# HGRN2 mixer: the level-0 score evacuation inside the head scan, and the interleaving of the last head's scan with the gate projection

A Trainium2 kernel in Tile, reviewed for correctness before it was run.

## The reference

~~~python
import math
import jax, jax.numpy as jnp
from jax import lax
import numpy as np
D_MODEL = 1024
BATCH = 1
SEQ = 512
DEPTH = 2
DEC_BATCH = 1
DEC_SEQ = 256
PAST_LEN = 128
N_MIXERS = 3
D_FF = 2816
NORM_EPS = 1e-6
HG_HEADS = 8
HG_KDIM = D_MODEL // HG_HEADS
HG_VDIM = D_MODEL // HG_HEADS
HG_CHUNK = 64
SW_HEADS = 16
SW_KV_HEADS = 4
SW_HEAD_DIM = D_MODEL // SW_HEADS
SW_WINDOW = 128
SW_BLOCK = 128
ROPE_THETA = 500000.0
ROPE_DIMS = SW_HEAD_DIM // 4
GRID_W = 64
NA_HEADS = 16
NA_HEAD_DIM = D_MODEL // NA_HEADS
NA_MAX_ROWS = 8
NA_COLS = 16
NA_QCOLS = 16
NA_KSPAN = NA_QCOLS + NA_COLS
N_LAYERS_A = len(range(0, DEPTH, N_MIXERS))
N_LAYERS_B = len(range(1, DEPTH, N_MIXERS))
N_LAYERS_C = len(range(2, DEPTH, N_MIXERS))
kernel_name = "hybrid_hgrn2_swa_natten_macaron_encoder"
F32 = jnp.float32
def rmsnorm(x, g):
    xf = x.astype(F32)
    y = xf * lax.rsqrt(jnp.mean(xf * xf, axis=-1, keepdims=True) + NORM_EPS)
    return (y * g.astype(F32)).astype(x.dtype)
def swiglu_ffn(x, w1, w2):
    gate, up = jnp.split(x @ w1, 2, axis=-1)
    return (jax.nn.silu(gate) * up) @ w2
def gla_chunk_scan(q, k, v, logf):
    B, T, H, K = q.shape
    V = v.shape[-1]
    C = HG_CHUNK
    N = T // C
    def to_chunks(a):
        return jnp.moveaxis(a.reshape(B, N, C, H, a.shape[-1]), 1, 0)
    qc, kc, vc, fc = to_chunks(q), to_chunks(k), to_chunks(v), to_chunks(logf)
    incl = jnp.asarray(np.tril(np.ones((C, C), dtype=bool)))
    def step(S, inp):
        qi, ki, vi, fi = inp
        qf, kf, vf = qi.astype(F32), ki.astype(F32), vi.astype(F32)
        b = jnp.cumsum(fi.astype(F32), axis=1)
        o_inter = jnp.einsum('bchk,bhkv->bchv', qf * jnp.exp(b), S)
        rel = b[:, :, None] - b[:, None, :]
        rel = jnp.where(incl[None, :, :, None, None], rel, -jnp.inf)
        A = jnp.einsum('bthk,btshk,bshk->bhts', qf, jnp.exp(rel), kf)
        o_intra = jnp.einsum('bhts,bshv->bthv', A, vf)
        b_end = b[:, -1]
        k_dec = kf * jnp.exp(b_end[:, None] - b)
        S_new = jnp.exp(b_end)[..., None] * S + jnp.einsum('bchk,bchv->bhkv', k_dec, vf)
        return S_new, (o_inter + o_intra).astype(v.dtype)
    S0 = jnp.zeros((B, H, K, V), F32)
    _, o = lax.scan(step, S0, (qc, kc, vc, fc))
    return jnp.moveaxis(o, 0, 1).reshape(B, T, H, V)
def hgrn2_mixer(x, w_in, w_o, g_norm, lb):
    B, T, _ = x.shape
    H, K, V = HG_HEADS, HG_KDIM, HG_VDIM
    q, i, g, f_fw, f_bw = jnp.split(x @ w_in, 5, axis=-1)
    q = q.reshape(B, T, H, K)
    i = i.reshape(B, T, H, V)
    def gates(fpre, lbd):
        lbd = lbd.astype(F32)
        f = lbd + (1.0 - lbd) * jax.nn.sigmoid(fpre.astype(F32))
        logf = jnp.log(f).reshape(B, T, H, K)
        k = (1.0 - f).reshape(B, T, H, K).astype(x.dtype)
        return k, logf
    k_f, logf_f = gates(f_fw, lb[0])
    k_b, logf_b = gates(f_bw, lb[1])
    o_fwd = gla_chunk_scan(q, k_f, i, logf_f)
    rev = lambda a: jnp.flip(a, axis=1)
    o_bwd = rev(gla_chunk_scan(rev(q), rev(k_b), rev(i), rev(logf_b)))
    o = (o_fwd + o_bwd).astype(F32)
    o = o * lax.rsqrt(jnp.mean(o * o, axis=-1, keepdims=True) + NORM_EPS)
    o = o * g_norm.astype(F32).reshape(H, V)
    o = o.reshape(B, T, H * V).astype(x.dtype) * jax.nn.silu(g)
    return o @ w_o
def rope_partial(x):
    T = x.shape[1]
    half = ROPE_DIMS // 2
    inv = jnp.exp(-jnp.arange(half, dtype=F32) * (2.0 / ROPE_DIMS) * math.log(ROPE_THETA))
    ang = jnp.arange(T, dtype=F32)[:, None] * inv[None, :]
    cos = jnp.cos(ang)[None, :, None, :]
    sin = jnp.sin(ang)[None, :, None, :]
    xr = x[..., :ROPE_DIMS].astype(F32)
    x1, x2 = xr[..., :half], xr[..., half:]
    rot = jnp.concatenate([x1 * cos - x2 * sin, x2 * cos + x1 * sin], axis=-1)
    return jnp.concatenate([rot.astype(x.dtype), x[..., ROPE_DIMS:]], axis=-1)
def window_gqa_mixer(x, w_qkv, w_o, sinks):
    B, T, _ = x.shape
    Hq, Hk, d = SW_HEADS, SW_KV_HEADS, SW_HEAD_DIM
    G = Hq // Hk
    L = SW_BLOCK
    nb = T // L
    q, k, v = jnp.split(x @ w_qkv, [Hq * d, Hq * d + Hk * d], axis=-1)
    q = rope_partial(q.reshape(B, T, Hq, d))
    k = rope_partial(k.reshape(B, T, Hk, d))
    v = v.reshape(B, T, Hk, d)
    pad = ((0, 0), (L, L), (0, 0), (0, 0))
    kb = jnp.pad(k, pad).reshape(B, nb + 2, L, Hk, d)
    vb = jnp.pad(v, pad).reshape(B, nb + 2, L, Hk, d)
    kband = jnp.concatenate([kb[:, :-2], kb[:, 1:-1], kb[:, 2:]], axis=2)
    vband = jnp.concatenate([vb[:, :-2], vb[:, 1:-1], vb[:, 2:]], axis=2)
    qb = q.reshape(B, nb, L, Hk, G, d)
    s = jnp.einsum('bnqhgd,bnkhd->bnhgqk', qb, kband).astype(F32) * (d ** -0.5)
    qpos = np.arange(nb)[:, None, None] * L + np.arange(L)[None, :, None]
    kpos = (np.arange(nb)[:, None, None] - 1) * L + np.arange(3 * L)[None, None, :]
    mask = (np.abs(kpos - qpos) <= SW_WINDOW) & (kpos >= 0) & (kpos < T)
    s = jnp.where(jnp.asarray(mask)[None, :, None, None], s, -jnp.inf)
    sink = sinks.astype(F32).reshape(Hk, G)[None, None, :, :, None, None]
    m = jnp.maximum(jnp.max(s, axis=-1, keepdims=True), sink)
    p = jnp.exp(s - m)
    denom = jnp.sum(p, axis=-1, keepdims=True) + jnp.exp(sink - m)
    o = jnp.einsum('bnhgqk,bnkhd->bnqhgd', (p / denom).astype(v.dtype), vband)
    return o.reshape(B, T, Hq * d) @ w_o
def neighbourhood_mixer(x, w_qkv, w_o, rpb):
    B, T, _ = x.shape
    H, d = NA_HEADS, NA_HEAD_DIM
    rows = T // GRID_W
    kr = min(NA_MAX_ROWS, rows)
    q, k, v = jnp.split(x @ w_qkv, 3, axis=-1)
    qg = q.reshape(B, rows, GRID_W, H, d)
    kg = k.reshape(B, rows, GRID_W, H, d)
    vg = v.reshape(B, rows, GRID_W, H, d)
    nqb = GRID_W // NA_QCOLS
    col_start = np.clip(np.arange(nqb) * NA_QCOLS - NA_COLS // 2, 0, GRID_W - NA_KSPAN)
    col_idx = col_start[:, None] + np.arange(NA_KSPAN)[None, :]
    qcol = np.arange(nqb)[:, None] * NA_QCOLS + np.arange(NA_QCOLS)[None, :]
    cs = np.clip(qcol - NA_COLS // 2, 0, GRID_W - NA_COLS)
    kcol = col_idx[:, None, :]
    col_valid = (kcol >= cs[..., None]) & (kcol < cs[..., None] + NA_COLS)
    dc = np.clip(kcol - qcol[..., None], -(NA_COLS - 1), NA_COLS - 1) + NA_COLS - 1
    bias_c = rpb.astype(F32)[:, :, dc]
    bias_c = jnp.where(jnp.asarray(col_valid)[None, None], bias_c, -jnp.inf)
    scale = d ** -0.5
    def row_block(r):
        rs = jnp.clip(r - kr // 2, 0, rows - kr)
        k_rows = lax.dynamic_slice_in_dim(kg, rs, kr, axis=1)
        v_rows = lax.dynamic_slice_in_dim(vg, rs, kr, axis=1)
        k_blk = k_rows[:, :, col_idx]
        v_blk = v_rows[:, :, col_idx]
        q_row = lax.dynamic_index_in_dim(qg, r, axis=1, keepdims=False)
        q_row = q_row.reshape(B, nqb, NA_QCOLS, H, d)
        s = jnp.einsum('bjqhd,bajchd->bhjqac', q_row, k_blk).astype(F32) * scale
        dr = rs + jnp.arange(kr) - r + NA_MAX_ROWS - 1
        bias = jnp.transpose(bias_c[:, dr], (0, 2, 3, 1, 4))
        s = s + bias[None]
        shp = s.shape
        p = jax.nn.softmax(s.reshape(shp[:4] + (kr * NA_KSPAN,)), axis=-1).reshape(shp)
        o = jnp.einsum('bhjqac,bajchd->bjqhd', p.astype(v.dtype), v_blk)
        return o.reshape(B, GRID_W, H * d)
    o = lax.map(row_block, jnp.arange(rows))
    o = jnp.moveaxis(o, 0, 1).reshape(B, T, H * d)
    return o @ w_o
def run_trunk(x, norm_g, final_norm_g, ffn_w1, ffn_w2, hg_w_in, hg_w_o, hg_g_norm, lb_all,
              sw_w_qkv, sw_w_o, sw_sinks, na_w_qkv, na_w_o, na_rpb):
    ia = ib = ic = 0
    for li in range(DEPTH):
        x = x + 0.5 * swiglu_ffn(rmsnorm(x, norm_g[li, 0]), ffn_w1[li, 0], ffn_w2[li, 0])
        h = rmsnorm(x, norm_g[li, 1])
        kind = li % N_MIXERS
        if kind == 0:
            mix = hgrn2_mixer(h, hg_w_in[ia], hg_w_o[ia], hg_g_norm[ia], lb_all[:, li])
            ia += 1
        elif kind == 1:
            mix = window_gqa_mixer(h, sw_w_qkv[ib], sw_w_o[ib], sw_sinks[ib])
            ib += 1
        else:
            mix = neighbourhood_mixer(h, na_w_qkv[ic], na_w_o[ic], na_rpb[ic])
            ic += 1
        x = x + mix
        x = x + 0.5 * swiglu_ffn(rmsnorm(x, norm_g[li, 2]), ffn_w1[li, 1], ffn_w2[li, 1])
    return rmsnorm(x, final_norm_g)
def setup_inputs(seed: int = 0) -> dict:
    key = jax.random.key(seed)
    ks = jax.random.split(key, 20)
    D = D_MODEL
    nrm = lambda k, shape, s: jax.random.normal(k, shape, F32) * s
    return {
        "x_prompt": nrm(ks[0], (BATCH, SEQ, D), 1.0),
        "x_sample": nrm(ks[1], (DEC_BATCH, DEC_SEQ, D), 1.0),
        "norm_g": 1.0 + nrm(ks[2], (DEPTH, 3, D), 0.02),
        "final_norm_g": 1.0 + nrm(ks[3], (D,), 0.02),
        "ffn_w1": nrm(ks[4], (DEPTH, 2, D, 2 * D_FF), D ** -0.5),
        "ffn_w2": nrm(ks[5], (DEPTH, 2, D_FF, D), D_FF ** -0.5),
        "hg_w_in": nrm(ks[6], (N_LAYERS_A, D, 5 * D), D ** -0.5),
        "hg_w_o": nrm(ks[7], (N_LAYERS_A, HG_HEADS * HG_VDIM, D), (HG_HEADS * HG_VDIM) ** -0.5),
        "hg_g_norm": 1.0 + nrm(ks[8], (N_LAYERS_A, HG_HEADS * HG_VDIM), 0.02),
        "hg_lb": nrm(ks[9], (2, DEPTH, HG_HEADS * HG_KDIM), 0.5),
        "sw_w_qkv": nrm(ks[10], (N_LAYERS_B, D, (SW_HEADS + 2 * SW_KV_HEADS) * SW_HEAD_DIM), D ** -0.5),
        "sw_w_o": nrm(ks[11], (N_LAYERS_B, SW_HEADS * SW_HEAD_DIM, D), (SW_HEADS * SW_HEAD_DIM) ** -0.5),
        "sw_sinks": nrm(ks[12], (N_LAYERS_B, SW_HEADS), 0.5),
        "na_w_qkv": nrm(ks[13], (N_LAYERS_C, D, 3 * NA_HEADS * NA_HEAD_DIM), D ** -0.5),
        "na_w_o": nrm(ks[14], (N_LAYERS_C, NA_HEADS * NA_HEAD_DIM, D), (NA_HEADS * NA_HEAD_DIM) ** -0.5),
        "na_rpb": nrm(ks[15], (N_LAYERS_C, NA_HEADS, 2 * NA_MAX_ROWS - 1, 2 * NA_COLS - 1), 0.1),
    }
def reference(x_prompt, x_sample, norm_g, final_norm_g, ffn_w1, ffn_w2, hg_w_in, hg_w_o,
              hg_g_norm, hg_lb, sw_w_qkv, sw_w_o, sw_sinks, na_w_qkv, na_w_o, na_rpb):
    lb_sm = jax.nn.softmax(hg_lb.astype(F32), axis=1)
    lb_all = jnp.cumsum(lb_sm, axis=1) - lb_sm[:, :1]
    y_prompt = run_trunk(x_prompt, norm_g, final_norm_g, ffn_w1, ffn_w2, hg_w_in, hg_w_o,
                         hg_g_norm, lb_all, sw_w_qkv, sw_w_o, sw_sinks, na_w_qkv, na_w_o, na_rpb)
    y_sample = run_trunk(x_sample, norm_g, final_norm_g, ffn_w1, ffn_w2, hg_w_in, hg_w_o,
                         hg_g_norm, lb_all, sw_w_qkv, sw_w_o, sw_sinks, na_w_qkv, na_w_o, na_rpb)
    return (y_prompt, y_sample)
_drawn_inputs = setup_inputs
def setup_inputs(seed=0):
    import zlib
    import numpy as np
    out = dict(_drawn_inputs(seed))
    spreads = {}
    factors = {'final_norm_g': 27.012,
     'hg_g_norm': 50.97,
     'sw_sinks': 200.0,
     'sw_w_qkv': 5.433,
     'sw_w_o': 5.441}
    for name, (base, spread) in spreads.items():
        noise = np.random.default_rng([zlib.crc32(name.encode()), seed]).standard_normal(out[name].shape)
        drawn = base * np.exp(spread * noise) if base else spread * noise
        out[name] = __import__('jax').numpy.asarray(drawn.astype(out[name].dtype))
    for name, factor in factors.items():
        out[name] = (out[name] * factor).astype(out[name].dtype)
    return out
~~~

## The kernel before

This version read memory that it had not written, or went out of bounds:

~~~text
RuntimeError: Attempt to read data for sbuf tensor hrs_5457 (id: 588) accessed memory that's uninitialized
~~~

Parts that the change does not touch are left out, as marked.

~~~python
import itertools
import math
from contextlib import ExitStack, nullcontext
import concourse.bass as bass
import concourse.tile as tile
from concourse import mybir
from concourse._compat import with_exitstack
F32 = mybir.dt.float32
F32R = mybir.dt.float32r
U8 = mybir.dt.uint8
AF = mybir.ActivationFunctionType
ALU = mybir.AluOpType
AX = mybir.AxisListType
P = 128
D = 1024
DFF = 2816
NC = D // P
NF = DFF // P
TA, TB = 512, 256
T = TA + TB
NBLK = T // P
EPS = 1e-6
HEADS = 8
LEVELS = 7
KV = 4
GQ = 4
HD = 64
RD = 16
NEG = -3.0e38
SEQS = ((0, TA), (TA, TB))
H = T // 2
HB = H // P
PLAIN = 2
GROUPS = (NF - PLAIN) // 4
WBUFS = 8
RAWBUFS = 4
SLOTS = 21
RING = 1024
PACKED = 1
UP = ("p1", "p7", "p2", "p5", "p4", "p6", "p3")
TOK = ("p1", "p2", "p7", "p6", "p5", "p4", "p3")
LEAD = ((0, 0), (0, 3), (0, 4), (1, 0))
DOWN = ("p1", "p2", "p5", "p4", "p7", "p6", "p3")
FACTOR = {"p1": "b00", "p2": "b10", "p3": "b11", "p4": "t4", "p5": "t1", "p6": "t2", "p7": "t3"}
class Trunk:
    def __init__(self, ctx, tc, consts):
        self.tc, self.nc = tc, tc.nc
        pool = lambda name, **kw: ctx.enter_context(tc.tile_pool(name=name, bufs=1, **kw))
# ... lines 49 to 63 left out
    def ps(self, n=512):
        t = self.pp.tile([P, 512], F32, tag="ps", name=self.name("ps"), bufs=8)
        return t[:, :n]
    def tmp(self, n, dt=F32):
        tag, bufs, size = ("tA", 8, TA) if n > TB else ("tB", 2, TB)
        t = self.tp.tile([P, size], dt, tag=tag, name=self.name(tag), bufs=bufs)
        return t[:, :n]
    def big(self, shape, dt=F32):
        return self.ap.tile(shape, dt, tag="big", name=self.name("big"), bufs=SLOTS)
    def stat(self, n, bufs=16):
        t = self.sp.tile([P, 8], F32, tag="stat", name=self.name("stat"), bufs=bufs)
        return t[:, :n]
    def xt(self):
        return self.xp.tile([P, D], F32, tag="x", name=self.name("x"), bufs=NBLK)
    def pairs(self, tiles):
        return [[(t[:, 0, lo : lo + n], t[:, 1, lo : lo + n]) for t in tiles] for lo, n in SEQS]
    def setup(self, consts):
# ... lines 81 to 83 left out
        self.eps = cp.tile([P, 1], F32, name="eps")
# ... lines 85 to 89 left out
        self.identr = cp.tile([P, P], F32R, name="ident_r")
# ... lines 91 to 100 left out
        self.cols = cp.tile([P, n], F32, name="cols")
        nc.vector.tensor_copy(self.cols, pt)
    def load_tables(self):
        nc, cp = self.nc, self.cp
        sinks = self.consts[5]
        self.nsinks = cp.tile([P, KV * GQ], F32, name="nsinks")
        nc.scalar.dma_start(self.nsinks, sinks.partition_broadcast(P))
        nc.gpsimd.tensor_scalar(self.nsinks, self.nsinks, -1.0, 1.0, ALU.mult, ALU.mult)
    def load_masks(self):
        raw = self.big([P, LEVELS + 1, P])
        self.masks = self.tp.tile([P, LEVELS + 1, P], U8, tag="tB", name=self.name("masks"), bufs=2)
# ... lines 112 to 125 left out
    def load_next(self):
# ... lines 127 to 131 left out
        for src in srcs:
            t = self.wp.tile([P, 1024], F32, tag="wr", name=self.name("wr"), bufs=RAWBUFS)
# ... lines 134 to 143 left out
    def wtile(self):
        return self.wp.tile([P, 1024], F32R, tag="w", name=self.name("w"), bufs=WBUFS)
    def plain_steps(self, key, raw, shape):
        def go():
            n = shape[0] * shape[1]
            hi, lo = (self.wtile()[:, :n].rearrange("p (a b) -> p a b", a=shape[0]) for _ in range(2))
            self.nc.scalar.copy(hi, raw)
            self.nc.vector.tensor_sub(lo, raw, hi.bitcast(F32))
            self.staged[key] = (hi, lo, 2)
        return [(2, go)]
    def quad_steps(self, key, raws, srcs, order):
# ... lines 155 to 164 left out
        for i, src in enumerate(three):
            t = self.wp.tile([P, 512], F32, tag="s3", name=self.name("s3"), bufs=2)
# ... lines 167 to 170 left out
        def split(name, srcs, eng=None):
# ... lines 172 to 177 left out
            for i, src in enumerate(srcs):
                h, l = (t[:, i * n : (i + 1) * n] for t in (hi, lo))
                nc.scalar.copy(h, src)
                (eng or nc.vector).tensor_sub(l, src, h.bitcast(F32))
            view = lambda t: t.rearrange("p (a b) -> p a b", a=4 if up else 2)
# ... lines 183 to 195 left out
    def tok_steps(self, key, srcs):
        nc = self.nc
        flat = lambda t: t.rearrange("p a b -> p (a b)")
        def fetch(src):
            t = self.wp.tile([P, 1024], F32, tag="wr", name=self.name("wr"), bufs=RAWBUFS)
# ... lines 201 to 207 left out
        s3 = [
            [self.wp.tile([P, 512], F32, tag="s3", name=self.name("s3"), bufs=2) for _ in range(2)],
# ... lines 210 to 270 left out
    def split(self, src, hi, lo):
        self.nc.scalar.copy(hi, src)
        self.nc.vector.tensor_sub(lo, src, hi.bitcast(F32))
    def load_x(self, srcs):
# ... lines 275 to 375 left out
    def spill_factors(self):
        self.kept = {}
        for name in ("t3", "t2", "t1", "t4"):
            for kp in range(2):
                t = self.kept[(name, kp)] = self.dp.tile([P, 4 * H], F32, name=self.name("kept"))
# ... lines 381 to 415 left out
    def up_plain(self, tag, j, half):
        pss = []
        for c in range(2):
            wh, wl = self.take((tag, j, c))
# ... lines 420 to 425 left out
            if half:
                self.done((tag, j, c))
            pss.append(ps)
        t = self.tmp(H)
        self.nc.scalar.activation(t, pss[0], AF.Silu)
        self.nc.vector.tensor_mul(t, t, pss[1])
        return t
    def product(self, key, name, src, ps, first, last):
# ... lines 434 to 446 left out
    def up_pair(self, tag, j):
# ... lines 448 to 452 left out
        p("p1", a, True, False)
        nc.scalar.copy(v, a)
        self.ahead()
        p("p7", c, True, False)
        nc.scalar.copy(w, c)
        self.ahead()
        p("p2", a, False, True)
# ... lines 460 to 478 left out
    def down_quad(self, tag, g, hid):
# ... lines 480 to 487 left out
        for name in DOWN:
            wh, wl = self.take((tag, "down", g, name))
            chain = {"p2": "p1", "p4": "p5", "p3": "p7"}.get(name, name)
            for i in range(HB):
# ... lines 492 to 507 left out
                x22 = cols(HB + i, 1)
                dst = {"p2": cols(i, 0), "p4": cols(i, 1), "p3": cols(HB + i, 0)}.get(name, x22)
                self.add_x(dst, ps, -0.5 if name in ("p1", "p5") else 0.5)
            self.done((tag, "down", g, name))
        if g == GROUPS - 1:
# ... lines 513 to 579 left out
    def spill_x(self):
        self.spill = self.dp.tile([NBLK, P, D], F32, name=self.name("spill"))
# ... lines 582 to 588 left out
    def plan_tok(self, tag, w, c0):
        for i in range(4):
            self.plan((tag, i), w[i * 256 : (i + 1) * 256, c0 : c0 + 512], (2, 512))
    def proj_tok(self, tag, evac):
        rest = None
        for gb in range(NBLK):
            s, b = (0, gb) if gb < 4 else (1, gb - 4)
            ps = self.ps()
            sl = slice(gb * P, (gb + 1) * P)
            for k in range(NC):
                key = (tag, k // 2)
                wh, wl = self.take(key)
                c = wh[:, k % 2, :], wl[:, k % 2, :]
                if self.h:
                    a = self.h[k][:, 0, sl], self.h[k][:, 1, sl]
                else:
                    lo = gb % HB * P
                    a = tuple(t[:, lo : lo + P] for t in self.operand(f"b{k // 4}{gb // HB}", k % 4))
                self.mm3(ps, a, c, k == 0, k == NC - 1)
                if k == 5:
                    self.run_later()
                if k % 2:
                    if gb == NBLK - 1:
                        self.done(key)
                    if k < NC - 1:
                        yield
            if rest:
                rest()
            rest = evac(s, b, ps)
            if rest and gb == NBLK - 1:
                self.later(rest)
            yield
    @staticmethod
    def weave(main, feed, pieces, steps=LEVELS + 1):
        used = 0
        for i, _ in enumerate(main):
            while used * steps < (i + 1) * pieces:
                used += 1
                next(feed, None)
    @staticmethod
    def drain(it):
        for _ in it:
            pass
    def lower_bounds(self, row0):
        nc = self.nc
        a = self.cols[:, row0 : row0 + 32].rearrange("p (d l h) -> p d l h", d=2, l=2)
        buf = self.cp.tile([P, 6, 2, HEADS], F32, name="lb_buf")
        mx, e0, e1, den, lb, om = (buf[:, i] for i in range(6))
        a0, a1 = a[:, :, 0, :], a[:, :, 1, :]
        nc.vector.tensor_max(mx, a0, a1)
        nc.vector.tensor_sub(e0, a0, mx)
        nc.vector.tensor_sub(e1, a1, mx)
        nc.scalar.activation(buf[:, 1:3], buf[:, 1:3], AF.Exp)
        nc.vector.tensor_add(den, e0, e1)
        nc.vector.reciprocal(den, den)
        nc.vector.tensor_mul(e0, e0, den)
        nc.vector.tensor_sub(lb, e0, e0)
        nc.vector.tensor_scalar(om, lb, -1.0, 1.0, ALU.mult, ALU.add)
        self.lb, self.om_lb = lb, om
    def tok_quad(self, key, evac):
        nc = self.nc
        banks, used = {}, []
        for name in TOK:
            ws = [self.take((*key, name, kp)) for kp in range(2)]
            chain = {"p2": "p1", "p4": "p5", "p3": "p7"}.get(name, name)
            for i in range(HB):
                if name == chain:
                    banks[(chain, i)] = self.ps()
                ps = banks[(chain, i)]
                sl = slice(i * P, (i + 1) * P)
                for k in range(4):
                    h, l = self.operand(FACTOR[name], k)
                    wh, wl = (t[:, k % 2, :] for t in ws[k // 2])
                    for q, (x, y) in enumerate(((h, wh), (h, wl), (l, wh))):
                        nc.tensor.matmul(
                            ps,
                            x[:, sl],
                            y,
                            start=name == chain and k == 0 and q == 0,
                            stop=k == 3 and q == 2,
                            skip_group_check=True,
                        )
                    if k == 1:
                        if used and i:
                            self.done(used.pop(0))
                        yield name, i, 0
                evac(name, i, ps)
                if i == HB - 1:
                    used += [(*key, name, kp) for kp in range(2)]
                if i == HB - 1 or (used and not i):
                    self.done(used.pop(0))
                yield name, i, 1
        for k in used:
            self.done(k)
    def hgrn_chunk(self, h, hd, c0, halves):
        key = ("hgrn", h, c0)
        wh, wl = self.take(key)
        if c0 == 0:
            if "qk" not in hd:
                hd["qk"] = self.big([P, 2, T])
            dst, func = hd["qk"][:, 0, :], AF.Copy
        else:
            if "f" not in hd:
                hd["f"] = self.big([P, 2, T])
            dst, func = hd["f"][:, 4 - c0, :], AF.Sigmoid
        for half in halves:
            ps = self.ps(H)
            for kk in range(NC):
                b = self.operand(f"b{kk // 4}{half}", kk % 4)
                self.mm3(ps, (wh[:, kk, :], wl[:, kk, :]), b, kk == 0, kk == NC - 1)
                if kk in (2, 5):
                    yield
            self.nc.scalar.activation(dst[:, half * H : (half + 1) * H], ps, func)
            if half:
                self.done(key)
            yield
    def hgrn_gates(self, h, hd):
        nc = self.nc
        qs, kd, f = hd["qk"][:, 0, :], hd["qk"][:, 1, :], hd["f"]
        q, k = (self.big([P, 2, T]) for _ in range(2))
        for d in range(2):
            fd, j = f[:, 1 - d, :], slice(h, h + 1)
            nc.vector.tensor_scalar(fd, fd, self.om_lb[:, d, j], self.lb[:, d, j], ALU.mult, ALU.add)
            nc.scalar.activation(k[:, d, :], fd, AF.Identity, bias=1.0, scale=-1.0)
            nc.vector.tensor_mul(q[:, 1 - d, :], qs, fd)
        nc.vector.tensor_add(kd, k[:, 0, :], k[:, 1, :])
        hd.update(h=h, qs=qs, kd=kd, q=q, k=k)
    def halves(self, t, l, par, d):
        return t[:, d, :].rearrange("p (b g j) -> p b g j", g=2, j=1 << l)[:, :, par, :]
    def scan_scores(self, pss, lhs, rhs):
        nc = self.nc
        for b in range(NBLK):
            s, i = (0, b) if b < 4 else (1, b - 4)
            nc.tensor.matmul(pss[s][:, i * P : (i + 1) * P], lhs(b), rhs(b), start=True, stop=True)
    def hgrn_scan(self, hd, v):
        nc = self.nc
        h, qs, kd, f, q, k = (hd[n] for n in ("h", "qs", "kd", "f", "q", "k"))
        ka = self.big([P, 2, T])
        kop, A = ka[:, 0, :], ka[:, 1, :]
        totals = self.big([P, 2, T])
        blk = lambda t, b: t[:, b * P : (b + 1) * P]
        def put(level, pss):
            for s, (off, n) in enumerate(SEQS):
                dst = A[:, off : off + n]
                if level == 0:
                    nc.scalar.copy(dst, pss[s])
                    continue
                nb = n // P
                m = self.masks[:, level, :].unsqueeze(1).to_broadcast([P, nb, P])
                r = lambda t: t.rearrange("p (b j) -> p b j", b=nb)
                nc.vector.copy_predicated(r(dst), m, r(pss[s]))
        def picked(t, J):
            return bass.AP(t.tensor, t.offset, [list(t.ap[0]), [2 * J, T // (2 * J)], [T + J, 2], [1, J]])
        def packed(t, J):
            return t.rearrange("p (b g j) -> p b g j", g=2, j=J)
        tot, base = f, 0
        for l in range(LEVELS):
            c, J = T >> l, 1 << l
            nc.scalar.copy(packed(kop, J), picked(k, J))
            if J <= PACKED:
                qop = self.big([P, T])
                nc.scalar.copy(packed(qop, J), picked(q, J))
            def rhs(b):
                if J <= PACKED:
                    return blk(qop, b)
                return bass.AP(
                    q.tensor, q.offset + b * P, [list(q.ap[0]), [2 * J, P // (2 * J)], [T + J, 2], [1, J]]
                )
            pss = [self.ps(n) for _, n in SEQS]
            self.scan_scores(pss, lambda b: blk(kop, b), rhs)
            put(l, pss)
            if l == 0:
                pss = [self.ps(n) for _, n in SEQS]
                self.scan_scores(pss, lambda b: blk(kd, b), lambda b: blk(qs, b))
                put(LEVELS, pss)
            part = [list(q.ap[0])]
            both = bass.AP(q.tensor, q.offset, part + [[T + J, 2], [2 * J, c // 2], [1, J]])
            t = bass.AP(tot.tensor, tot.offset + base + 1, [list(tot.ap[0]), [T - 1, 2], [2, c // 2], [0, J]])
            nc.vector.tensor_mul(both, both, t)
            for d in range(2):
                xv = self.halves(k, l, d, d)
                t = tot[:, 1 - d, base + 1 - d : base + c : 2].unsqueeze(2).to_broadcast([P, c // 2, J])
                nc.vector.tensor_mul(xv, xv, t)
            nbase = 0 if l == 0 else base + c
            nc.vector.tensor_mul(
                totals[:, :, nbase : nbase + c // 2], tot[:, :, base : base + c : 2], tot[:, :, base + 1 : base + c : 2]
            )
            tot, base = totals, nbase
            yield
        F, Bk = 1, 0
        order = ((0, 0), (0, 1), (0, 2), (0, 4), (1, 1), (1, 2), (1, 3), (1, 5))
        kT = self.big([P, 12, P])
        S = self.big([P, 12, P])
        squares = kT[:, 8:, :], S[:, 8:10, :]
        for half in range(2):
            pt = self.ps()
            for i in range(4):
                d, b = order[half * 4 + i]
                nc.tensor.transpose(pt[:, i * P : (i + 1) * P], blk(k[:, d, :], b), self.ident)
            nc.scalar.copy(kT[:, half * 4 : half * 4 + 4, :], pt.rearrange("p (a b) -> p a b", a=4))
        vb = lambda b: v[b][:, h * P : (h + 1) * P]
        pds = []
        for half in range(2):
            pd = self.ps()
            for i in range(4):
                d, b = order[half * 4 + i]
                nc.tensor.matmul(pd[:, i * P : (i + 1) * P], kT[:, half * 4 + i, :], vb(b), start=True, stop=True)
            pds.append(pd)
        state = {}
        for d, steps in ((0, ((0, None), (1, 0), (2, 1), (4, None))), (1, ((3, None), (2, 3), (1, 2), (5, None)))):
            for b, prev in steps:
                i = order.index((d, b))
                ds = pds[d][:, (i % 4) * P : (i % 4 + 1) * P]
                if prev is None:
                    nc.scalar.copy(S[:, i, :], ds)
                else:
                    dec = totals[:, 1 - d, base + b : base + b + 1]
                    nc.vector.scalar_tensor_tensor(S[:, i, :], S[:, order.index((d, prev)), :], dec, ds, ALU.mult, ALU.add)
                state[(d, b)] = S[:, i, :]
        yield
        pos = [self.ps(n) for _, n in SEQS]
        for b in range(NBLK):
            s, i = (0, b) if b < 4 else (1, b - 4)
            o = pos[s][:, i * P : (i + 1) * P]
            terms = [(blk(A, b), vb(b))]
            if (0, b - 1) in state and b != 4:
                terms.append((blk(q[:, F, :], b), state[(0, b - 1)]))
            if (1, b + 1) in state and b != 3:
                terms.append((blk(q[:, Bk, :], b), state[(1, b + 1)]))
            for j, (l_, r_) in enumerate(terms):
                nc.tensor.matmul(o, l_, r_, start=(j == 0), stop=(j == len(terms) - 1))
        for s, (off, n) in enumerate(SEQS):
            nb = n // P
            sq = squares[s]
            nc.scalar.square(sq, pos[s].rearrange("p (b j) -> p b j", b=nb))
            for b in range(nb):
                nc.scalar.copy(vb(off // P + b), pos[s][:, b * P : (b + 1) * P])
            nc.vector.tensor_reduce(
                self.hss[:, h, off // P : off // P + nb], sq, AX.X, ALU.add
            )
    def plan_hgrn(self, w_in, w_o):
        def chunk(h, c):
            lo = c * D + h * P
            self.plan(("hgrn", h, c), w_in[:, lo : lo + P], (NC, P))
        for h, c in LEAD:
            chunk(h, c)
        def quad(key, lo):
            rows = w_in[:, lo : lo + D].rearrange("(k m a p) c -> k m p a c", k=2, m=2, p=P)
            srcs = [[rows[k][m][:, :, c * 512 : (c + 1) * 512] for m in range(2)] for c in range(2) for k in range(2)]
            self.plan_quad(key, srcs, None, TOK)
        quad(("v",), D)
        for h in range(1, HEADS):
            for c in (0, 3, 4):
                if (h, c) not in LEAD:
                    chunk(h, c)
        quad(("g",), 2 * D)
        self.plan_out("hg_o", w_o, True)
    def plan_out(self, tag, w_o, by_cols=False):
        for one in range(2):
            for two in range(2):
                half, c = (two, one) if by_cols else (one, two)
                for i in range(2):
                    lo = half * 512 + i * 256
                    self.plan((tag, half, c, i), w_o[lo : lo + 256, c * 512 : (c + 1) * 512], (2, 512))
    def plan_swa(self, w_qkv, w_o):
        for tag, c in (("kv", D), ("q0", 0), ("q1", 512)):
            self.plan_tok(tag, w_qkv, c)
        self.plan_out("sw_o", w_o)
    def hgrn(self, lb_row, gn_row, next_row):
        nc = self.nc
        with self.tc.issue_after(self.last_act), self.tc.issue_after(self.last_dve):
            self.lower_bounds(lb_row)
        self.later(self.spill_x)
        self.hss = self.cp.tile([P, HEADS, NBLK], F32, name="hss")
        heads = [{} for _ in range(HEADS)]
        for half in range(2):
            for n, (h, c) in enumerate(LEAD):
                for i, _ in enumerate(self.hgrn_chunk(h, heads[h], c, (half,))):
                    if half == 0 and n and i != 1:
                        self.run_later()
            self.run_later(len(self.deferred))
        vs = {}
        def vtile(b):
            if b not in vs:
                vs[b] = self.xt()
            return vs[b]
        cols = lambda b, c: vtile(b)[:, c * 512 : (c + 1) * 512]
        def evac_v(name, i, ps):
            x11, x12, x21, x22 = cols(i, 0), cols(HB + i, 0), cols(i, 1), cols(HB + i, 1)
            if name == "p1":
                nc.scalar.activation(x22, ps, AF.Copy, scale=-1.0)
            elif name == "p2":
                nc.scalar.copy(x11, ps)
            elif name == "p4":
                nc.vector.tensor_add(x21, ps, x22)
            elif name == "p3":
                nc.vector.tensor_sub(x12, ps, x22)
            elif name == "p5":
                nc.vector.tensor_sub(x22, x22, ps)
            else:
                nc.vector.tensor_add(x22, ps, x22)
        self.spill_factors()
        for at in self.tok_quad(("v",), evac_v):
            if at == ("p6", HB - 1, 1):
                self.load_masks()
                self.hgrn_gates(0, heads[0])
        scan = lambda hd: self.hgrn_scan(hd, vs)
        def stream():
            for h in range(1, HEADS):
                for c in (0, 3, 4):
                    if (h, c) not in LEAD:
                        yield from self.hgrn_chunk(h, heads[h], c, range(2))
                self.hgrn_gates(h, heads[h])
        rs = self.cp.tile([P, HEADS, NBLK], F32, name="hrs")
        def rstds(part):
            r = rs[:, part * 4 : part * 4 + 4, :]
            nc.scalar.activation(r, self.hss[:, part * 4 : part * 4 + 4, :], AF.Sqrt, bias=self.eps, scale=1.0 / P)
            nc.vector.reciprocal(r, r)
        wide = lambda: self.big([P, HB, 512])
        gq = {}
        def evac_g(name, i, ps):
            if name == "p1":
                if i == 0:
                    gq["x22"] = wide()
                nc.scalar.activation(gq["x22"][:, i], ps, AF.Copy, scale=-1.0)
                return
            if name == "p2":
                if i == 0:
                    gq["x11"] = wide()
                nc.scalar.activation(gq["x11"][:, i], ps, AF.Silu)
                return
            x22 = gq["x22"][:, i]
            if name == "p5":
                nc.vector.tensor_sub(x22, x22, ps)
                if i == 0:
                    gq["s22"] = wide()
                nc.scalar.activation(gq["s22"][:, i], x22, AF.Silu)
                gated(1, 1, i)
            elif name in ("p4", "p3"):
                q = "x21" if name == "p4" else "x12"
                if i == 0:
                    gq[q] = wide()
                t = gq[q][:, i]
                if name == "p4":
                    nc.vector.tensor_add(t, ps, x22)
                else:
                    nc.vector.tensor_sub(t, ps, x22)
                nc.scalar.activation(t, t, AF.Silu)
                gated(int(name == "p3"), int(name == "p4"), i)
            else:
                nc.vector.tensor_add(x22, ps, x22)
        def gated(half, part, i):
            b = half * HB + i
            sg = gq["s22" if half and part else f"x{part + 1}{half + 1}"][:, i]
            for j in range(4):
                h = part * 4 + j
                u = vs[b][:, h * P : (h + 1) * P]
                nc.vector.scalar_tensor_tensor(
                    u, u, rs[:, h, b : b + 1], sg[:, j * P : (j + 1) * P], ALU.mult, ALU.mult
                )
        uT = [None] * HEADS
        def turned(half, part):
            for h in range(4 * part, 4 * part + 4):
                if half == 0:
                    uT[h] = self.big([P, 2, T], F32R)
                pt = self.ps(H)
                for i in range(HB):
                    src = vs[half * HB + i][:, h * P : (h + 1) * P]
                    nc.tensor.transpose(pt[:, i * P : (i + 1) * P], src, self.ident)
                gn = self.cols[:, gn_row + h : gn_row + h + 1]
                hi, lo = (uT[h][:, i, half * H : (half + 1) * H] for i in range(2))
                nc.scalar.activation(hi, pt, AF.Copy, scale=gn)
                nc.vector.scalar_tensor_tensor(lo, pt, gn, hi.bitcast(F32), ALU.mult, ALU.subtract)
        def gate():
            need = {"p1": "t3", "p2": "t2", "p7": "t1", "p6": "t4"}
            for at in self.tok_quad(("g",), evac_g):
                if at[1:] == (HB - 1, 1) and at[0] in need:
                    self.reload_factor(need[at[0]])
                yield at
        feed = itertools.chain(stream(), gate())
        for h in range(HEADS - 1):
            self.weave(scan(heads[h]), feed, 16 if h == 0 else 18)
        rstds(0)
        self.weave(scan(heads[-1]), feed, 22)
        rstds(1)
        for at in feed:
            if at[0] == "p6" and at[2]:
                gated(0, 0, at[1])
            elif at == ("p5", 1, 0):
                turned(0, 0)
            elif at == ("p3", 1, 0):
                turned(0, 1)
                self.reload_x(range(HB))
        wo = self.out_cols("hg_o", uT, next_row)
        for _ in range(2):
            next(wo)
        turned(1, 1)
        for _ in range(2):
            next(wo)
        turned(1, 0)
        self.reload_x(range(HB, NBLK))
        self.drain(wo)
    def rotate(self, ps, heads, pos, t):
        nc = self.nc
        v = lambda t: t.rearrange("p (h d) -> p h d", d=HD)
        x, tv = v(ps), v(t)
        nc.scalar.copy(tv[:, :, RD:], x[:, :, RD:])
        c, sn = (self.rope[:, pos, i, :].unsqueeze(1) for i in range(2))
        h2 = RD // 2
        nc.vector.tensor_mul(tv[:, :, :RD], x[:, :, :RD], c.to_broadcast([P, heads, RD]))
        rv = self.tmp(heads * RD).rearrange("p (h d) -> p h d", d=RD)
        nc.vector.tensor_mul(rv[:, :, :h2], x[:, :, h2:RD], sn[:, :, :h2].to_broadcast([P, heads, h2]))
        nc.vector.tensor_mul(rv[:, :, h2:], x[:, :, :h2], sn[:, :, h2:].to_broadcast([P, heads, h2]))
        nc.vector.tensor_add(tv[:, :, :RD], tv[:, :, :RD], rv)
    def transpose_r(self, dst, src):
        self.nc.tensor.transpose(dst.bitcast(F32R), src, self.identr)
    def swa(self, next_row):
        nc = self.nc
        self.load_bands()
        self.later(self.spill_x)
        kT = [self.big([P, 2, T], F32R) for _ in range(KV)]
        vv = [self.big([P, 3, KV, P], F32R) for _ in range(2)]
        def put_kv(s, b, ps):
            off, n = SEQS[s]
            gb = off // P + b
            st = self.big([P, KV, 2, P], F32R)
            kh, kl = st[:, :, 0, :], st[:, :, 1, :]
            k = self.tmp(256)
            self.rotate(ps[:, :256], KV, b, k)
            self.split(k.rearrange("p (h d) -> p h d", d=HD), kh[:, :, :HD], kl[:, :, :HD])
            nc.scalar.copy(kh[:, :, HD:], kh[:, :, :HD].bitcast(F32))
            nc.scalar.copy(kl[:, :, HD:], kl[:, :, :HD].bitcast(F32))
            src = ps[:, 256:].rearrange("p (g d) -> p g d", d=HD)
            v = vv[gb // 3][:, gb % 3]
            nc.scalar.copy(v[:, :, :HD], src)
            nc.vector.tensor_sub(v[:, :, HD:], src, v[:, :, :HD].bitcast(F32))
            def rest():
                for g in range(KV):
                    pt = self.ps(256)
                    for i in range(2):
                        self.transpose_r(pt[:, i * P : (i + 1) * P], st[:, g, i, :])
                    nc.scalar.copy(kT[g][:, :, gb * P : (gb + 1) * P], pt.rearrange("p (a b) -> p a b", a=2))
            return rest
        self.drain(self.proj_tok("kv", put_kv))
        qtok = {}
        def put_q(half):
            def f(s, b, ps):
                gb = SEQS[s][0] // P + b
                if half and gb % 3 == 0:
                    hold.append(self.big([P, 3, 512]))
                t = hold[gb // 3][:, gb % 3] if half else self.xt()[:, :512]
                self.rotate(ps, 512 // HD, b, t)
                for gg in range(2):
                    qtok[(s, b, half * 2 + gg)] = t[:, gg * 256 : (gg + 1) * 256]
            hold = []
            return f
        tiles = [None] * NC
        of = {}
        def units(gs):
            def alloc(g):
                if g not in of:
                    of[g] = self.big([P, 2, T])
                return of[g]
            for g in gs:
                for s, (off, n) in enumerate(SEQS):
                    for b in range(n // P):
                        q = lambda s=s, b=b, g=g: qtok[(s, b, g)]
                        yield Unit(self, s, b, g, q, kT, vv, lambda g=g: alloc(g))
        def split_out(gs):
            for g in gs:
                for i in range(2):
                    for s, (off, n) in enumerate(SEQS):
                        if s == 0:
                            tiles[2 * g + i] = self.big([P, 2, T], F32R)
                        t = tiles[2 * g + i]
                        hi, lo = t[:, 0, off : off + n], t[:, 1, off : off + n]
                        src = of[g][:, i, off : off + n]
                        nc.scalar.copy(hi, src)
                        nc.vector.tensor_sub(lo, src, hi.bitcast(F32))
        q = itertools.chain(self.proj_tok("q0", put_q(0)), self.proj_tok("q1", put_q(1)))
        wo = self.out_proj("sw_o", 0, tiles, None)
        for _ in range(8):
            next(q)
        piece = lambda g: lambda: next(g, None)
        extra = [(i * 5 / 4 - 4, piece(q)) for i in range(16)]
        extra += [(18 + 2 * i, piece(q)) for i in range(25)]
        extra.append((46, self.reload_x))
        extra.append((60, lambda: split_out((0,))))
        extra.append((65, lambda: split_out((1,))))
        extra += [(66 + i * 3 / 2, piece(wo)) for i in range(24)]
        extra.append((84, lambda: split_out((2,))))
        self.pipeline(list(units(range(KV))), extra)
        split_out((3,))
        self.drain(wo)
        self.drain(self.out_proj("sw_o", 1, tiles, next_row))
    def out_proj(self, tag, half, act, next_row):
        for c in range(2):
            for b in range(NBLK):
                ps = self.ps()
                sl = slice(b * P, (b + 1) * P)
                for i in range(4):
                    key = (tag, half, c, i // 2)
                    wh, wl = self.take(key)
                    t = act[half * 4 + i]
                    self.mm3(ps, (t[:, 0, sl], t[:, 1, sl]), (wh[:, i % 2, :], wl[:, i % 2, :]), i == 0, i == 3)
                    if i == 1:
                        if b == NBLK - 1:
                            self.done(key)
                        yield
                self.add_x(self.x[b][:, c * 512 : (c + 1) * 512], ps, 1.0)
                if b == NBLK - 1:
                    self.done(key)
                if half and c:
                    self.after_block(b, next_row)
                    if b >= 4:
                        self.run_later()
                elif not half and b % 2:
                    self.run_later()
                yield
    def out_cols(self, tag, act, next_row):
        for c in range(2):
            for group in ((0,), (1,), (2,), (3, 4, 5)):
                banks = {}
                for half in range(2):
                    for b in group:
                        if not half:
                            banks[b] = self.ps()
                        sl = slice(b * P, (b + 1) * P)
                        for i in range(4):
# ... lines 1118 to 1171 left out
class Unit:
# ... lines 1173 to 1183 left out
    def query(self):
        k = self.k
        q = self.q().rearrange("p (h d) -> p h d", d=HD)
        st = k.wp.tile([P, 512], F32R, tag="s3", name=k.name("s3"), bufs=2)
        self.st = st.rearrange("p (h d) -> p h d", d=P)
        k.split(q, self.st[:, :, :HD], self.st[:, :, HD:])
    def turn(self):
# ... lines 1191 to 1194 left out
        self.qT = k.tmp(512, F32R)
        nc.scalar.copy(self.qT, pt)
    def scores(self, i):
        k, nc = self.k, self.k.nc
# ... lines 1199 to 1250 left out
    def finish(self):
        k, nc = self.k, self.k.nc
        low = k.tmp(512)
        nc.scalar.copy(low[:HD, :], self.po[HD:, :])
        of = self.of()
        lo = self.off + self.b * P
# ... lines 1257 to 1326 left out
_INS = [
# ... lines 1328 to 1341 left out
_OUTS = [((1, TA, D), "float32"), ((1, TB, D), "float32")]
def kernel(**inputs):
# ... lines 1344 to 1352 left out
    for name, a in given.items():
        arrays[f"in_{name}_dram"] = a
        args.append(nc.dram_tensor(f"in_{name}_dram", a.shape, _mybir.dt.from_np(a.dtype), kind="ExternalInput").ap())
    for i, (shape, dtype) in enumerate(_OUTS):
        dt = _mybir.dt.from_np(_np.dtype(dtype))
        args.append(nc.dram_tensor(f"out_{i}_dram", shape, dt, kind="ExternalOutput").ap())
# ... lines 1359 to 1364 left out
~~~

## The change

The change aims to stop the gate projection's evacuation from using the per-head reciprocal norms in `rs` before the second `rstds` call has written them. It draws fewer pieces of the projection stream while the last head is scanned, so that the `p5` product is evacuated after `rstds(1)`. It also moves the level-0 score copy out of PSUM from ScalarE to VectorE, the engine that already does the masked copies of the other levels.

~~~diff
--- before.py
+++ after.py
@@ -730,9 +730,9 @@
         def put(level, pss):
             for s, (off, n) in enumerate(SEQS):
                 dst = A[:, off : off + n]
                 if level == 0:
-                    nc.scalar.copy(dst, pss[s])
+                    nc.vector.tensor_copy(dst, pss[s])
                     continue
                 nb = n // P
                 m = self.masks[:, level, :].unsqueeze(1).to_broadcast([P, nb, P])
                 r = lambda t: t.rearrange("p (b j) -> p b j", b=nb)
@@ -968,9 +968,9 @@
         feed = itertools.chain(stream(), gate())
         for h in range(HEADS - 1):
             self.weave(scan(heads[h]), feed, 16 if h == 0 else 18)
         rstds(0)
-        self.weave(scan(heads[-1]), feed, 22)
+        self.weave(scan(heads[-1]), feed, 20)
         rstds(1)
         for at in feed:
             if at[0] == "p6" and at[2]:
                 gated(0, 0, at[1])
~~~

## The check

The check is the build for the chip, then a run in the instruction-level simulator with its race detector on. The run must end, and the outputs must be finite and agree with the reference within bounds. The ways it can end:

A. it passes
B. a data race: two accesses to the same memory (SBUF, PSUM or DRAM) that nothing orders, a PSUM bank conflict among them
C. a semaphore race: a wait that different increments can meet, or an increment or clear that is not ordered with a wait and can change what the wait sees
D. deadlock or hang: instructions wait on each other for ever, whether the build finds the cycle, the simulator stops, or the run times out
E. NaN or inf turns up in an output or on the way
F. wrong values: finite, but they differ from the reference by more than the check allows
G. a read of memory that was never written or still holds another tile's data, or an access out of bounds
H. the build refuses the kernel: no space, an operand or instruction that the hardware rules do not allow, or a check of the builder such as low-precision accumulation
I. the chip stops the program with an error

## The review, before the run

**Where the stream stands at each call (the riskiest place).** `weave` discards what `next(feed, None)` returns and pulls exactly `pieces` items. `hgrn_scan` yields seven times in its level loop and once after the states, which matches `steps=LEVELS + 1` = 8.

- `hgrn_chunk` with `range(2)` yields 3 per half, so 6 per chunk. Head 1 has two chunks left, because (1,0) is in `LEAD`, giving 12. Heads 2 to 7 give 18 each. `stream()` therefore yields 120 items.
- Seven weaves pull 16 + 6·18 = 124. Four items of `gate()` are gone before `rstds(0)`.
- `tok_quad` yields twice per `i`, six per product. In `TOK` order the gate items are p1 1–6, p2 7–12, p7 13–18, p6 19–24, p5 25–30, p4 31–36, p3 37–42.

With 22 pieces the last weave reached item 26, `("p5", 0, 1)`. `evac_g` had then already called `gated(1, 1, 0)`, which reads `rs[:, 4..7, 3]` before `rstds(1)`. That is exactly the reported `hrs` error, so the count is confirmed.

With 20 pieces it ends at item 24, `("p6", 2, 1)`. The first `p5` evacuation now follows `rstds(1)`, and the uninitialised read is gone.

**What those pulls swallow.** The half 0, part 0 gating is not in `evac_g`. It runs only in the final loop: `if at[0] == "p6" and at[2]: gated(0, 0, at[1])`. The items that trigger it are 20, 22 and 24. All three are now consumed and dropped inside the last `weave`, so the final loop starts at `("p5", 0, 0)` and never sees a `p6`.

No other line calls `gated(0, 0, ·)`: `p5` calls (1,1), `p4` calls (0,1) and `p3` calls (1,0). To leave all three triggers in the feed, the last weave may pull at most 15.

**Consequence.** `vs[0..2]`, heads 0–3, keep the raw scan output that `nc.scalar.copy(vb(off // P + b), ...)` put there. At `("p5", 1, 0)`, `turned(0, 0)` transposes those tiles and multiplies by `gn`, with no reciprocal norm and no `silu(g)`.

The memory is written and ordered, so nothing trips over it. Prompt tokens 0–383 send wrong values for half of the 1024 features into `w_o`. `hg_g_norm` is scaled by about 51, so the mixer is a large part of the residual. Window attention carries the error into block 3. The sample sequence lies in blocks 4 and 5 and stays right. An error this size exceeds any plausible tolerance.

**Checked and found safe.**
- `hgrn_gates(7)` runs at pull 121, inside the weave of head 6 (pulls 107–124), before the scan of head 7 starts. Heads 1 and 2 get their gates at pulls 13 and 31, also in time.
- `rstds(0)` reads `hss` for heads 0–3 and `rstds(1)` for heads 4–7. Both come after the scans that write them.
- `nc.vector.tensor_copy(dst, pss[s])` reads fp32 PSUM and writes fp32 SBUF. The Trainium skill's page on PSUM allows VectorE to read PSUM. Shapes are unchanged, [P, 512] and [P, 256], and it has a single tensor input.
- The level-0 write of `A` precedes every `copy_predicated` into it, and both are now on VectorE. Tile supplies the PSUM and SBUF waits, so no race or semaphore hazard is added.
- Slots: `s22` is now first written after the last scan has ended, which adds no pressure on the 21 `big` slots. `x11` is written at `p2` and never read. It is released after its write, so it cannot block.
- The reloads of `t3`, `t2`, `t1` and `t4` are inside `gate()` itself, so discarding items does not skip them.
- Raw scan output is finite and later passes through RMS norms, so NaN or inf is unlikely.

The place that deserves the least trust is the pair `self.weave(scan(heads[-1]), feed, 20)` and the `p6` test in the loop after it.

Chances: A 3%, B 1%, C 0.5%, D 2%, E 1%, F 90%, G 2%, H 0.3%, I 0.2%.

Forecast: F.

## The result

The version gave wrong values.

~~~text
output 0 (1, 512, 1024): relative error 1.142e+00 (under 2e-2 is asked for); farthest at (0, 293, 638): 86.54048156738281 for -83.91009521484375
output 1 (1, 256, 1024): relative error 2.169e-05 (under 2e-2 is asked for); farthest at (0, 77, 968): -31.197338104248047 for -31.190340042114258
~~~

## The repair

A later version passed the same check. Against the failing version:

~~~diff
--- before.py
+++ after.py
@@ -934,24 +934,25 @@
                 else:
                     nc.vector.tensor_sub(t, ps, x22)
                 nc.scalar.activation(t, t, AF.Silu)
                 gated(int(name == "p3"), int(name == "p4"), i)
             else:
                 nc.vector.tensor_add(x22, ps, x22)
         def gated(half, part, i):
             b = half * HB + i
             sg = gq["s22" if half and part else f"x{part + 1}{half + 1}"][:, i]
-            for j in range(4):
-                h = part * 4 + j
-                u = vs[b][:, h * P : (h + 1) * P]
-                nc.vector.scalar_tensor_tensor(
-                    u, u, rs[:, h, b : b + 1], sg[:, j * P : (j + 1) * P], ALU.mult, ALU.mult
-                )
+            u = vs[b][:, part * 512 : (part + 1) * 512]
+            nc.vector.tensor_mul(u, u, sg)
+        def scaled(part, blocks):
+            for b in blocks:
+                for h in range(4 * part, 4 * part + 4):
+                    u = vs[b][:, h * P : (h + 1) * P]
+                    nc.scalar.activation(u, u, AF.Copy, scale=rs[:, h, b : b + 1])
         uT = [None] * HEADS
         def turned(half, part):
             for h in range(4 * part, 4 * part + 4):
                 if half == 0:
                     uT[h] = self.big([P, 2, T], F32R)
                 pt = self.ps(H)
                 for i in range(HB):
                     src = vs[half * HB + i][:, h * P : (h + 1) * P]
                     nc.tensor.transpose(pt[:, i * P : (i + 1) * P], src, self.ident)
@@ -963,24 +964,29 @@
             need = {"p1": "t3", "p2": "t2", "p7": "t1", "p6": "t4"}
             for at in self.tok_quad(("g",), evac_g):
                 if at[1:] == (HB - 1, 1) and at[0] in need:
                     self.reload_factor(need[at[0]])
                 yield at
         feed = itertools.chain(stream(), gate())
         for h in range(HEADS - 1):
             self.weave(scan(heads[h]), feed, 16 if h == 0 else 18)
         rstds(0)
+        scaled(0, range(NBLK))
         self.weave(scan(heads[-1]), feed, 20)
         rstds(1)
+        rest = [*range(HB, NBLK), *range(HB)]
+        for i in range(HB):
+            gated(0, 0, i)
         for at in feed:
-            if at[0] == "p6" and at[2]:
-                gated(0, 0, at[1])
-            elif at == ("p5", 1, 0):
+            if rest:
+                scaled(1, rest[:1])
+                del rest[0]
+            if at == ("p5", 1, 0):
                 turned(0, 0)
             elif at == ("p3", 1, 0):
                 turned(0, 1)
                 self.reload_x(range(HB))
         wo = self.out_cols("hg_o", uT, next_row)
         for _ in range(2):
             next(wo)
         turned(1, 1)
         for _ in range(2):
~~~

## Which parts matter

Each of these was run through the same check:

- only the part of the repair at lines 943 to 948 (from `for j in range(4):`) of the failing version: gave wrong values, as before

## Why

**The fault.** Two lines of `hgrn` disagree about who sees the `p6` items of the gate projection. `self.weave(scan(heads[-1]), feed, 20)` pulls items and drops what `next(feed, None)` returns. The loop after it does work that hangs on those items: `if at[0] == "p6" and at[2]: gated(0, 0, at[1])`. That is the only call of `gated(0, 0, ·)`, since `evac_g` calls (1, 1) at `p5`, (0, 1) at `p4` and (1, 0) at `p3`.

**The arithmetic.**
- A two-half `hgrn_chunk` yields 6 items. Head 1 has two chunks outside `LEAD`, and heads 2 to 7 have three each, so `stream()` gives 12 + 6·18 = 120.
- `hgrn_scan` yields 8 times, so each `weave` pulls exactly its `pieces`. The first seven pull 16 + 6·18 = 124, which is 4 items into `gate()`.
- `tok_quad` yields 6 items per product. In `TOK` order `p6` is gate items 19 to 24, and those with `at[2]` equal to 1 are 20, 22 and 24.
- The last weave takes gate items 5 to 24. The final loop begins at `("p5", 0, 0)` and never meets a `p6`.

Blocks 0 to 2, heads 0 to 3, therefore keep the raw scan output. `turned(0, 0)` transposes it with neither `rs` nor `silu(g)` applied.

**The message.** Those blocks are prompt tokens 0 to 383. The farthest element of output 0 is token 293, in block 2. The sample lies in blocks 4 and 5, whose gating is called from `evac_g`, and output 1 agrees to 2.169e-05.

**Before the change.** With 22 pieces the weave ended at gate item 26, so the three triggers were lost then too. It also ran `gated(1, 1, 0)` before `rstds(1)`, which is the earlier read of `hrs`. Twenty pieces ended that read and exposed the loss behind it.

**The repair.** The lines that bring back the missing work are `for i in range(HB):` and `gated(0, 0, i)` after `rstds(1)`. They call the gating directly, so it no longer hangs on items that a weave may drop, though the pulls must still have passed `p2`, which writes `x11`. This is a cure. The removed `p6` test could no longer fire.

The other lines split the work of `gated`. The new `gated` multiplies by `silu(g)` only, and `scaled` applies `rs` on ScalarE: part 0 before the last weave, part 1 one block per item of the final loop. The two must come together. The run of lines 943 to 948 alone gave wrong values, as it must: it drops `rs` from every gating and still omits the (0, 0) calls.

A smaller repair keeps the old `gated` and adds only the three `gated(0, 0, i)` calls after `rstds(1)` (not run). `rs` for heads 0 to 3 and `x11` are ready there, and the old `gated` already applies `rs`. Lowering 20 to 15 would leave all three triggers in the feed (not run).

`nc.vector.tensor_copy(dst, pss[s])` has nothing to do with the fault, since the version that passed keeps it.

**Not settled.** No run isolates the three calls from `scaled`. The message gives one element per output, so how the error spreads over the prompt tokens is inferred from the code.

## On a chip

Yes. The gating instructions for blocks 0 to 2, heads 0 to 3 are never issued, so a chip would run the same program and return the same kind of wrong prompt output, with no error raised by this fault. This rests on the code; no chip run is shown.

## The review in hindsight

The review was right in both cause and letter. The deciding step was to number the items of the feed, first confirming the count against the earlier `hrs` error (22 pieces reach `("p5", 0, 1)`), and then asking what the dropped items were needed for: "All three are now consumed and dropped inside the last `weave`". Its prediction that the sample sequence stays right matches output 1.

One wording is loose. "Now consumed" reads as if the change had caused the loss, but by the review's own count 22 pieces also swallowed items 20, 22 and 24. The fault was already there and stood behind the uninitialised read. Its claim that window attention carries the error into block 3 follows from the reference, but no run shown tests it.

## What to carry to other kernels

When the number of items drawn from a generator is tuned, list every consumer of that generator and what each does with an item. A consumer that discards items silently cancels any work that another loop hangs on them. After curing an uninitialised read by moving the draw point, count again: here the read had hidden the missing work, and the next run ended with finite, wrong values. For work that must happen, check that no other consumer can take the item it hangs on; the version that passed calls `gated(0, 0, i)` directly. Work placed inside the generator runs when the item is drawn, so check that what it reads has been written by then, as `rs` had not been at the earlier read.
